# A change to a kernel

A Trainium2 kernel in raw Bass. Each change is traced through the code before it is run; then its result is given, and at the end why.

## The inputs

From the reference program:

~~~python
D_MODEL = 1024
BATCH = 1
SEQ = 256
DEPTH = 1
GRID_W = 64
MEM_LEN = 256
HG_HEADS = 8
HG_DIM = 128
HG_WIDTH = HG_HEADS * HG_DIM
HG_CHUNK = 64
NA_HEADS = 8
NA_DIM = 64
NA_WIDTH = NA_HEADS * NA_DIM
NA_KH = 8
NA_KW = 16
CA_HEADS = 4
CA_DIM = 128
CA_WIDTH = CA_HEADS * CA_DIM
N_BRANCH = 3
D_FF = 2816
CONV_W = 3
EPS = 1e-6
F_FLOOR = 1e-12
MASK_NEG = -1e30
IN_SIZES = (HG_WIDTH,) * 5 + (NA_WIDTH,) * 3 + (CA_WIDTH,) + (D_MODEL,) * N_BRANCH
IN_COLS = sum(IN_SIZES)
DEPTH_2 = 2
N_MIXERS = 2
N_RWKV_LAYERS = (DEPTH_2 + 1) // 2
N_GMLP_LAYERS = DEPTH_2 // 2
N_MEM = 256
RWKV_HEAD = 64
RWKV_HEADS = D_MODEL // RWKV_HEAD
LORA_DECAY = 64
LORA_AAA = 64
LORA_GATE = 160
GN_EPS = 64e-5
GMLP_CHUNK = 128
GMLP_WIDTH = 2 * D_MODEL
GMLP_GROUP_DIM = 128
GMLP_GROUPS = GMLP_WIDTH // GMLP_GROUP_DIM
XATTN_HEADS = 4
XATTN_HEAD_DIM = D_MODEL // XATTN_HEADS
RMS_EPS = 1e-6
_drawn_inputs = setup_inputs
def setup_inputs(seed=0):
    out = dict(first_inputs(seed))
    for name, value in second_inputs(seed + 1).items():
        if name != "x":
            out[name + "_2"] = value
    return out
def setup_inputs(seed=0):
    import zlib
    import numpy as np
    out = dict(_drawn_inputs(seed))
    spreads = {}
    factors = {'norm_mix': 3.487,
     'hg_gnorm': 4.847,
     'na_rpb': 3.557,
     'mem_norm': 8.0,
     'conv_b': 5.129,
     'mem_norm_2': 6.436,
     'xattn_norm_2': 8.0,
     'rwkv_w1_2': 4.467,
     'rwkv_w2_2': 4.595,
     'rwkv_k_k_2': 3.447,
     'rwkv_ln_b_2': 8.0,
     'gmlp_v_norm_2': 6.969,
     'ffn2_norm_2': 3.661,
     'gmlp_b_s_2': 2.883}
    for name, (base, spread) in spreads.items():
        noise = np.random.default_rng([zlib.crc32(name.encode()), seed]).standard_normal(out[name].shape)
        drawn = base * np.exp(spread * noise) if base else spread * noise
        out[name] = __import__('jax').numpy.asarray(drawn.astype(out[name].dtype))
    for name, factor in factors.items():
        out[name] = (out[name] * factor).astype(out[name].dtype)
    return out
~~~

## The kernel

This version passes the check below. Parts that the changes do not touch are left out, as marked.

~~~python
from contextlib import ExitStack
import numpy as np
import concourse.bass as bass
from concourse import mybir
F32 = mybir.dt.float32
F32R = mybir.dt.float32r
I32 = mybir.dt.int32
ALU = mybir.AluOpType
ACT = mybir.ActivationFunctionType
AX = mybir.AxisListType.X
P = 128
D = 1024
KT = D // P
T = 256
TB = T // P
FF = 2816
FIT = FF // 256
FP = KT * T
HG_H, HG_D = 8, 128
NA_H, NA_D, NA_COLS, NA_WIN = 8, 64, 64, 16
# ... lines 21 to 30 left out
BANKS = 4
# ... lines 32 to 62 left out
SEG, BLK = {}, {}
_seg = _blk = 0
for _name, _banks, _blocks in SEGMENTS:
    SEG[_name], BLK[_name] = _seg, _blk
    _seg += _banks
    _blk += _blocks
N_BLK = _blk
OPERAND = {n: i for i, n in enumerate(
    ["mem", "mix0", "hg", "merged", "ffn0", "ffn1", "rw0", "rw1", "rw2", "rw3", "rw4", "rw5", "lora", "rw_o", "mem2",
     "x0", "ffn2", "ffn3", "mix2", "gm0", "gm1", "x1", "ffn4"])}
# ... lines 73 to 84 stand in the diff
rw_t rw_t_sb rw_m rw_m_sb rw_lm rw_y rw_y_sb rw_z rw_z_sb rw_rhs rw_rhs_sb rw_u rw_u_sb rw_ds rw_s rw_yt
rw_yt_sb rw_mean rw_cent rw_sq rw_var rw_varsb rw_std rw_out gm_vnorm gm_vstd gm_vout gm_mask gm_mix gm_mixed
""".split()
class Bag:
    pass
class Link:
    def __init__(self, eng, sem):
        self.eng, self.sem, self.n, self.iv = eng, sem, 0, 0
    def __call__(self, ins):
        self.n += 1
        ins.then_inc(self.sem, 1)
        self.eng.wait_ge(self.sem, self.n + self.iv)
# ... lines 97 to 101 left out
def build(nc, a):
    ctx = ExitStack()
    with ctx:
# ... lines 105 to 114 left out
        t.h, (t.h_r,) = both("h")
        t.sq, (t.sq_r,) = both("sq")
        t.work, (t.work_r,) = both("work")
# ... lines 118 to 120 left out
        t.pages, t.page_r = both("pages", N_PAGES)
        t.page = [t.pages[:, i * FP:(i + 1) * FP] for i in range(N_PAGES)]
        t.const = sb("const", [P, N_CONST])
        t.param = sb("param", [P, N_PARAM])
        t.rstd = sb("rstd", [P, T])
# ... lines 126 to 129 left out
        t.ps = ctx.enter_context(nc.psum_tensor("ps", [P, 8, 512], F32))
# ... lines 131 to 134 left out
        def _(sp):
            load_program(sp, a, t, s)
        @block.tensor
        def _(pe):
            tensor_program(pe, t, s)
        @block.scalar
        def _(act):
            scalar_program(act, a, t, s)
        @block.vector
        def _(dve):
            vector_program(dve, t, s)
        @block.gpsimd
        def _(pool):
# ... lines 148 to 150 left out
def par(t, name, i=0, n=1):
    c = PCOL[name] + i
    return t.param[:, c:c + n]
def tiles(ap, n=KT):
    return ap.rearrange("p (n t) -> p n t", n=n)
def load_program(sp, a, t, s):
    def load(n, slot, first=False):
        if not first:
            sp.wait_ge(s["low_done"], n * 2 - 2)
        src = a.stream[n] if isinstance(n, int) else a.stream[bass.ds(n, 1)].rearrange("a p n -> p (a n)")
# ... lines 161 to 165 left out
        load(n, n, first=True)
    sp.dma_start(t.x[:], a.x_t).then_inc(s["x_in"], 16)
    for row in range(T // NA_COLS):
        part = slice(NA_COLS * (1 - row % 2), NA_COLS * (2 - row % 2))
        dst = t.page[14 + row // 2][part, :].rearrange("p (h r c) -> p h r c", h=NA_H, r=4)
# ... lines 171 to 178 left out
def tensor_program(pe, t, s):
    ps = t.ps
# ... lines 181 to 192 left out
    def up_block(n, bank, b, act, name=None):
        bank_free(n)
        for hf in range(2):
# ... lines 196 to 204 left out
            mm.then_inc(s["piece_done"], 1)
    def token_block(n, bank, b, act, name=None):
        bank_free(n)
        for hf in range(2):
# ... lines 209 to 216 left out
            mm.then_inc(s["piece_done"], 1)
    def half_project(seg, act):
        for n in range(4):
# ... lines 220 to 226 left out
            mm.then_inc(s["piece_done"], 1)
    def project(seg, act, first=0, n=4, groups=1, token=False, name=None):
        n0, b0 = SEG[seg] + first, BLK[seg] + first
        body = token_block if token else up_block
        if groups > 1:
            with pe.Fori(0, groups) as i:
                for k in range(n):
                    body(i * n + (n0 + k), (n0 + k) % BANKS, At(i * n + (b0 + k), b0 + k), act)
            return
        for k in range(n):
            body(n0 + k, (n0 + k) % BANKS, b0 + k, act, None if k else name)
    def operand_part(name, k):
        if name and k % 2 == 0:
            pe.wait_ge(s["op_low"], 4 * OPERAND[name] + (k // 2 + 1))
    def operand(name):
        pe.wait_ge(s["op_low"], 4 * (OPERAND[name] + 1))
    def norm_sum(name):
        for hf in range(2):
            pe.wait_ge(s["norm_part"], 2 * NORM[name] + hf + 1)
            mm = pe.matmul(ps[:, 4, 0:T], cst(t, "ones"), t.work[:, hf * T:(hf + 1) * T], start=hf == 0, stop=hf == 1)
# ... lines 247 to 253 stand in the diff
            hid = hidden_parts(t, buf)
            for k in range(2):
                w = piece(blk, k)
                for j in range(KT):
                    mm = split_mm(ps[:, 4 + j // 2, (j % 2) * T:(j % 2 + 1) * T], [x[:, j * P:(j + 1) * P] for x in w],
# ... lines 259 to 265 stand in the diff
            pe.matmul(ps[:, bank, :], t.zrow[:, :], t.zrow[:, 0:1].broadcast_to([P, 512]), start=True, stop=True,
                      skip_group_check=True)
        with pe.Fori(0, (FIT - 1) // 2) as i:
            for k in range(2):
                r = b + 2 + 3 * k
                for j in range(2):
                    m = n + 2 + 2 * k + j
                    up_block(i * 4 + m, m % BANKS, At(i * 6 + (r + j), r + j), norm_parts)
                down(i * 2 + k, At(i * 6 + (r + 2), r + 2), k)
        last = b + 3 * FIT - 1
        pe.wait_ge(s["hidden_ready"], (f + 1) * FIT)
        parts, hid = (piece(last, 0), piece(last, 1)), hidden_parts(t, 0)
        for j in range(KT):
            for k in range(2):
                mm = split_mm(ps[:, 4 + j // 2, (j % 2) * T:(j % 2 + 1) * T], [x[:, j * P:(j + 1) * P] for x in parts[k]],
                              [x[:, k * T:(k + 1) * T] for x in hid], start=False, stop=False)
            if j % 2:
                mm.then_inc(s["acc_done"], 1)
        pe.wait_ge(s["acc_done"], 4 * (f + 1))
        pe.sem_inc(s["piece_done"], 2)
    def attention(g0, heads, q, k, v, kcs, dcs, dst_rows, bias=None):
        def scores(g):
            h = g - g0
            if g >= 2:
                pe.wait_ge(s["att_exp"], g - 1)
# ... lines 291 to 297 left out
            mm.then_inc(s["att_scores"], 1)
        def turn(g):
            pe.wait_ge(s["att_prob"], g + 1)
# ... lines 301 to 320 left out
                scores(g + 1)
            turn(g)
            mix(g)
    pe.wait_ge(s["consts_in"], 32)
# ... lines 325 to 332 stand in the diff
    project("w_in", norm_parts, first=24, n=2, token=True)
    project("w_in", norm_parts, first=26, n=2)
    project("w_in", norm_parts, first=28, groups=3)
    half = FP // 2
    pe.wait_ge(s["u_evac"], SEG["w_in"] + 28)
# ... lines 338 to 386 left out
    for i, seg in enumerate(("rw_r", "rw_k", "rw_v")):
        project(seg, mix_parts(t, i), name=f"rw{i}")
# ... lines 389 to 392 left out
    first = [[x[k // 4][:, (k % 4) * 256:(k % 4) * 256 + 256] for k in range(KT)] for x in (wh, wl)]
    gate2 = piece(b + 1, 0)
    for bank, i, w in ((4, 3, [[x[:, 0:P] for x in y] for y in first]),
                       (5, 4, [[x[:, 0:P] for x in y] for y in first]),
                       (6, 5, [[x[:, P:] for x in y] for y in first]),
                       (7, 5, [[x[:, k * P:(k + 1) * P] for k in range(KT)] for x in gate2])):
# ... lines 399 to 434 left out
    for q in range(12):
        src = (t.page[9], t.page[5], t.page[6])[q // 4]
# ... lines 437 to 494 left out
    rhs, usb, st = t.page[5][:, 0:1024], t.page[5][:, 1024:], t.page[6][:, 0:1024]
    vt, bt, kt_ = t.page[1], t.page[2], t.page[4]
    def mat(base, c, e, b):
        page = base[c // 4]
# ... lines 499 to 503 left out
    for n_ in range(NCH):
# ... lines 505 to 520 left out
        pe.wait_ge(s["rw_rhs_sb"], 2 * (n_ + 1))
# ... lines 522 to 528 left out
        pe.wait_ge(s["rw_u_sb"], 2 * (n_ + 1))
# ... lines 530 to 548 left out
        pe.wait_ge(s["rw_yt_sb"], q + 1)
        pe.matmul(ps[:, q, :], cst(t, "head_ones"), t.page[8][:, q * 512:(q + 1) * 512],
                  start=True, stop=True).then_inc(s["rw_mean"], 1)
    for q in range(4):
# ... lines 553 to 566 stand in the diff
                  lambda h, c: t.page[14][:, (2 * h + c) * T:(2 * h + c + 1) * T],
                  lambda h, c, mb: t.page[15][:, mb * D + h * XA_D + c * P:mb * D + h * XA_D + (c + 1) * P],
                  2, 2, whole)
        for k in range(4):
            n = SEG[f"xo{i}"] + k
            bank_free(n)
            for hf in range(2):
# ... lines 574 to 583 left out
                mm.then_inc(s["piece_done"], 1)
# ... lines 585 to 623 left out
        self.number, self.first = number, first
# ... lines 625 to 661 left out
def norm_table(t, s):
    x, h, seg = t.x[:, :], t.h[:, :], SEG
    up = lambda n, f: (s["x_up"], 4 * f + 2, 2)
    rows = {
        "mem": (t.page[0], (s["mem_in"], 16, 0), ("mem_norm", 0), t.page[1]),
# ... lines 667 to 673 stand in the diff
        "ffn2": (x, (s["u_evac"], seg["xo0"] + 2, 2), ("ffn2_norm_2", 0), h),
        "ffn3": (x, (s["x_up"], 8 + 2, 2), ("ffn1_norm_2", 8), h),
        "mix2": (x, (s["x_up"], 12 + 2, 2), ("mix_norm_2", 8), h),
        "x1": (x, (s["u_evac"], seg["gm_o"] + 2, 2), ("xattn_norm_2", 8), h),
        "ffn4": (x, (s["u_evac"], seg["xo1"] + 2, 2), ("ffn2_norm_2", 8), h),
# ... lines 679 to 681 left out
def NORM_HIGH(t, name):
    return {"mem": t.page_r[2], "mem2": t.page_r[4]}.get(name, t.sq_r)
def NORM_LOW(t, name):
    return {"mem": t.page_r[1], "mem2": t.page_r[3]}.get(name, t.h_r)
def scalar_program(act, a, t, s):
    ps = t.ps
    norms = norm_table(t, s)
    f = act.activation
    def high(b):
# ... lines 691 to 694 left out
        act.wait_ge(s["raw_in"][b0 % 2], (b0 // 2 + 1) * 16 if isinstance(b, int) else b * 8 + (16 - b0 % 2 * 8))
        for hf in range(2):
            if not isinstance(b, int) or b0 >= 2:
                act.wait_ge(s["piece_done"], b * 2 + (hf - 3))
            f(t.wh[(2 * b0 + hf) % PIECE_SLOTS][:], t.raw[b0 % 2][:, hf * 1024:(hf + 1) * 1024],
              ACT.Copy).then_inc(s["high_done"], 1)
    def highs(seg, first=0, n=4):
        for k in range(n):
            high(BLK[seg] + first + k)
    def operand_high(name, src, dst, ready, width=512):
        for q in range(4):
# ... lines 706 to 726 stand in the diff
        if len(dst.shape) == 3:
            src = src.rearrange("p (b c) -> p b c", b=dst.shape[1])
        f(dst, src, func).then_inc(s["u_evac"], 1)
    def take_run(seg, page, first=0, n=4, func=ACT.Copy):
        for k in range(n):
            high(BLK[seg] + first + k)
            take(SEG[seg] + first + k, (SEG[seg] + first + k) % BANKS, BLK[seg] + first + k,
                 page[:, k * 512:(k + 1) * 512], func)
    def take_groups(seg, page0, first, groups, func=ACT.Copy):
        n0, b0 = SEG[seg] + first, BLK[seg] + first
# ... lines 737 to 742 left out
    def take_tokens(seg, region, width, first=0, n=4, func=ACT.Copy):
        for k in range(n):
            high(BLK[seg] + first + k)
            dst = region.rearrange("p (b c) -> p b c", b=TB)[:, :, k * 256:(k + 1) * 256]
            take(SEG[seg] + first + k, (SEG[seg] + first + k) % BANKS, BLK[seg] + first + k, dst, func)
    def attention(g0, heads, scale, cols, dst):
        def exp(g):
            buf, st = att_buf(t, g), (g % 2) * 8
            act.wait_ge(s["att_max"], g + 1)
            if g >= 2:
                act.wait_ge(s["att_turned"], g - 1)
            for qb in range(TB):
                src = ps[:, 4 + g % 2, qb * 256:(qb + 1) * 256]
                ins = f(buf[:, qb * 256:(qb + 1) * 256], src, ACT.Exp, bias=t.stat[:, st + 2 + qb:st + 3 + qb],
                        scale=scale, accum_out=t.stat[:, st + 4 + qb:st + 5 + qb])
            ins.then_inc(s["att_exp"], 1)
        exp(g0)
        for g in range(g0, g0 + heads):
# ... lines 761 to 765 left out
            f(att_turned(t, g), ps[:, 6, :], ACT.Copy).then_inc(s["att_turned_sb"], 1)
            act.wait_ge(s["att_out"], g + 1)
            out = dst(g - g0)
            rows = slice(out[0], out[1])
            f(out[2], ps[rows, 7, 0:cols], ACT.Copy).then_inc(s["att_high"], 1)
    act.wait_ge(s["consts_in"], 32)
# ... lines 772 to 782 stand in the diff
    take_tokens("w_in", t.page[6][:, 0:1024], 512, first=24, n=2)
    take_run("w_in", t.page[6][:, 1024:2048], first=26, n=2)
    act.wait_ge(s["u_evac"], SEG["w_in"] + 20)
    for src, dst in ((2, 11), (3, 12)):
        f(t.page[dst], t.page[src], ACT.Sigmoid).then_inc(s["hg_sig"], 1)
        f(t.page[src], t.page[src], ACT.Sigmoid, scale=-1.0).then_inc(s["hg_sig"], 1)
    take_groups("w_in", 7, 28, 3, ACT.Sigmoid)
    f(t.page[0], t.page[0], ACT.Silu).then_inc(s["hg_silu"], 1)
    f(t.page[4], t.page[4], ACT.Silu).then_inc(s["hg_silu"], 1)
# ... lines 792 to 807 left out
    for q in range(4):
        c = slice(q * 512, (q + 1) * 512)
        act.wait_ge(s["hg_av"], q + 1)
        f(t.page[5][:, c], ps[:, 4 + q, :], ACT.Copy, scale=HG_D ** -0.5).then_inc(s["hg_o"], 1)
        act.wait_ge(s["hg_o"], q + 1)
        f(t.page[6][:, c], t.page[5][:, c], ACT.Square).then_inc(s["hg_sq"], 1)
# ... lines 814 to 816 left out
    operand_high("hg", t.page[5], t.page_r[6], lambda q: act.wait_ge(s["hg_out"], q + 1))
    highs("hg_o")
    operand_high("merged", t.page[10], t.page_r[11], lambda q: act.wait_ge(s["merged"], q + 1))
    highs("w_out")
    def hidden_high(fi, st, k):
        act.wait_ge(s["hidden_made"], st + (fi * FIT + 1))
# ... lines 823 to 829 stand in the diff
        def two_steps(i, first=False):
            for k in range(2):
                r = b + 2 + 3 * k
                blk = [i * 6 + (r + j) if isinstance(i, int) else At(i * 6 + (r + j), r + j) for j in range(3)]
                step = (i * 2 + (1 + k), i * 4 + (2 + 2 * k), (1 + k) % 2, first and k == 0)
                high(blk[0])
                early(*step)
                high(blk[1])
                late(*step)
                high(blk[2])
        trips = (FIT - 1) // 2
        if fi == 0:
            two_steps(0, first=True)
        last = trips - 1 if fi == N_FFN - 1 else trips
        with act.Fori(int(fi == 0), last) as i:
            two_steps(i)
# ... lines 846 to 857 stand in the diff
            col = tile + (j % 2 + FF // P * (j // 2))
            if isinstance(col, int):
# ... lines 860 to 866 stand in the diff
        f(t.page[k][:, 0:512], t.page[k][:, 0:512], ACT.Gelu_apprx_tanh).then_inc(s["gelu_ready"], 1)
        hidden_high(0, st, k)
    assert SEG["ffn0"] % 2 == 0
    ffn(0, "ffn0", lambda *step: None, conv_middle)
# ... lines 871 to 883 stand in the diff
        if isinstance(step, int):
            operand_high(f"rw{step}", t.page[1 + step], t.page_r[10 + step],
                         lambda q: act.wait_ge(s["rw_mix"], 4 * step + q + 1))
        else:
            k = int(step[1:])
            high(BLK["rw_r"] + k)
            take(None, (SEG["rw_r"] + k) % BANKS, BLK["rw_r"] + k,
                 t.pages[:, 7 * FP + k * 512:7 * FP + (k + 1) * 512])
    highs("lora", n=1)
    act.wait_ge(s["piece_done"], 2 * BLK["lora"] + 3)
# ... lines 894 to 896 left out
    for j in range(2):
        ins = f(t.work[:, (2 + j) * T:(3 + j) * T], ps[:, 6 + j, 0:T], ACT.Sigmoid)
    ins.then_inc(s["lora_mid"], 1)
    act.wait_ge(s["lora_mid"], 1)
    operand_high("lora", t.work[:, 0:1024], t.sq_r[:, 0:1024], lambda q: None, 256)
    for which, name in ((0, "rwkv_w0_2"), (1, "rwkv_a0_2")):
        if which:
            act.wait_ge(s["piece_done"], 2 * BLK["lora"] + 4)
        else:
            act.wait_ge(s["lora_mm"], 1)
        for j in range(KT):
            ins = f(t.page[11 + which][:, j * T:(j + 1) * T], ps[:, 4 + j // 2, (j % 2) * T:(j % 2 + 1) * T],
                    ACT.Sigmoid, bias=par(t, name, j))
        ins.then_inc(s["lora_out"], 1)
    highs("lora", 1, 2)
    act.wait_ge(s["piece_done"], 2 * BLK["lora"] + 6)
    f(t.page[13][:, 0:1024].rearrange("p (a b) -> p a b", a=2), ps[:, 4:6, :], ACT.Copy)
    f(t.page[13][:, 1024:].rearrange("p (a b) -> p a b", a=2), ps[:, 6:8, :], ACT.Copy).then_inc(s["lora_out"], 1)
    for q in range(4):
        c = slice(q * 512, (q + 1) * 512)
        act.wait_ge(s["rw_kk"], q + 1)
        f(t.sq[:, c], t.page[1][:, c], ACT.Square).then_inc(s["rw_kk2"], 1)
# ... lines 919 to 924 left out
    f(t.page[3], t.page[3], ACT.Exp, scale=-RATE).then_inc(s["rw_exp"], 1)
    f(t.page[4], t.page[2], ACT.Exp, scale=RATE).then_inc(s["rw_exp"], 1)
    f(t.page[10], t.page[2], ACT.Exp, scale=-RATE).then_inc(s["rw_exp"], 1)
    for q in range(12):
        dst = (t.page[1], t.page[2], t.page[4])[q // 4]
        b, half = q % 4 // 2, q % 2
        act.wait_ge(s["rw_t"], q + 1)
        f(dst[:, b * D + half * 512:b * D + (half + 1) * 512], ps[:, 4 + q % 4, :], ACT.Copy).then_inc(s["rw_t_sb"], 1)
    for c0 in range(0, KT, 2):
        for lv in range(len(LEVELS) - 1):
            for c in (c0, c0 + 1):
                act.wait_ge(s["rw_y"], inv_at(c, lv) + 1)
                f(inv_buf(t, c).y, ps[:, 4 + 2 * (c % 2), :], ACT.Copy).then_inc(s["rw_y_sb"], 1)
    for n_ in range(NCH):
        po = slice(CH * (n_ % 2), CH * (n_ % 2 + 1))
        act.wait_ge(s["rw_rhs"], n_ + 1)
        f(t.page[5][po, 512:1024], ps[po, 1, :], ACT.Copy, scale=-1.0).then_inc(s["rw_rhs_sb"], 1)
        act.wait_ge(s["rw_u"], n_ + 1)
        f(t.page[5][po, 1536:2048], ps[po, 3, :], ACT.Copy).then_inc(s["rw_u_sb"], 1)
# ... lines 944 to 948 left out
    for q in range(4):
        f(t.page[8][:, q * 512:(q + 1) * 512], ps[:, 4 + q, :], ACT.Copy).then_inc(s["rw_yt_sb"], 1)
    for q in range(4):
        c = slice(q * 512, (q + 1) * 512)
        act.wait_ge(s["rw_cent"], q + 1)
        f(t.sq[:, c], t.page[8][:, c], ACT.Square).then_inc(s["rw_sq"], 1)
    for q in range(4):
        c = slice(q * 512, (q + 1) * 512)
# ... lines 957 to 976 stand in the diff
    v2 = t.pages[:, 2 * FP:4 * FP].rearrange("p (b c) -> p b c", b=TB)
    with act.Fori(0, 2) as i:
        for k in range(4):
            b = At(i * 4 + (BLK["gm_v"] + k), BLK["gm_v"] + k)
            high(b)
            take(None, (SEG["gm_v"] + k) % BANKS, b, v2[:, :, bass.ds(i * 1024 + k * 256, 256)], ACT.Gelu_apprx_tanh)
    act.wait_ge(s["u_evac"], SEG["gm_v"] + 8)
    for b in range(TB):
        ins = f((t.sq, t.work)[b][:, :], t.page[2 + b], ACT.Square, accum_out=t.stat[:, 16 + b:17 + b])
    ins.then_inc(s["gm_vnorm"], 1)
    act.wait_ge(s["gm_vvar"], 1)
    f(t.stat[:, 18:20], t.stat[:, 18:20], ACT.Sqrt).then_inc(s["gm_vstd"], 1)
    for page in range(2):
        operand_high(f"gm{page}", t.page[7 + page], t.page_r[10 + page],
# ... lines 991 to 1000 stand in the diff
    ps = t.ps
    norms = norm_table(t, s)
    link = Link(dve, s["dve_chain"])
    ts, tt, stt = dve.tensor_scalar, dve.tensor_tensor, dve.scalar_tensor_tensor
    def low(b):
        b0 = block0(b) + AHEAD
        if isinstance(b, int) and b0 >= N_BLK:
            return
        b = b + AHEAD
        for hf in range(2):
            i = (2 * b0 + hf) % PIECE_SLOTS
            dve.wait_ge(s["high_done"], b * 2 + (hf + 1))
            tt(t.wl[i][:], t.raw[b0 % 2][:, hf * 1024:(hf + 1) * 1024], t.wh[i][:].bitcast(F32),
               ALU.subtract).then_inc(s["low_done"], 1)
    def lows(seg, first=0, n=4):
        for k in range(n):
            low(BLK[seg] + first + k)
    def low_groups(seg, first, groups):
        with dve.Fori(0, groups) as i:
            for k in range(4):
                low(At(i * 4 + (BLK[seg] + first + k), BLK[seg] + first + k))
    def operand_low(name, src, high, dst, width=512):
        for q in range(4):
# ... lines 1024 to 1054 stand in the diff
            dve.wait_ge(s["acc_done"], 4 * f_ + q + 1)
            stt(t.x[:, c], ps[:, 4 + q, :], scale, t.x[:, c], ALU.mult, ALU.add).then_inc(s["x_up"], 1)
    def attention(g0, heads, scale, cols, dst):
        def pre(g):
            st = (g % 2) * 8
            src = ps[:, 4 + g % 2, :].rearrange("p (b m) -> p b m", b=TB)
            dve.wait_ge(s["att_scores"], g + 1)
            link(dve.tensor_reduce(t.stat[:, st:st + 2], src, AX, ALU.max))
            ts(t.stat[:, st + 2:st + 4], t.stat[:, st:st + 2], -scale, None,
               ALU.mult).then_inc(s["att_max"], 1)
        def low_out(g):
            lo, hi, high_, low_ = dst(g - g0)
            dve.wait_ge(s["att_high"], g + 1)
            tt(low_, ps[lo:hi, 7, 0:cols], high_.bitcast(F32), ALU.subtract).then_inc(s["att_low"], 1)
        pre(g0)
        for g in range(g0, g0 + heads):
            if g + 1 < g0 + heads:
                pre(g + 1)
            st, buf = (g % 2) * 8, att_buf(t, g)
            dve.wait_ge(s["att_exp"], g + 1)
            link(dve.reciprocal(t.stat[:, st + 6:st + 8], t.stat[:, st + 4:st + 6]))
            for qb in range(TB):
                c = slice(qb * 256, (qb + 1) * 256)
                ins = ts(buf[:, c], buf[:, c], t.stat[:, st + 6 + qb:st + 7 + qb], None, ALU.mult)
            ins.then_inc(s["att_prob"], 1)
# ... lines 1080 to 1085 left out
    logits = par(t, "hg_lb_logits", 0, 16)
    tt(t.lb[:, 0:16], logits, logits, ALU.subtract).then_inc(s["lb_zero"], 1)
    norm("mem")
    dve.wait_ge(s["lb_exp"], 1)
    link(dve.reciprocal(t.lb[:, 32:48], t.lb[:, 16:32]))
    link(tt(t.lb[:, 16:32], t.lb[:, 16:32], t.lb[:, 32:48], ALU.mult))
# ... lines 1092 to 1099 stand in the diff
    for d in range(2):
        dve.wait_ge(s["hg_sig"], 2 * d + 1)
        fp = t.page[11 + d]
        for h in range(HG_H):
            c = slice(h * T, (h + 1) * T)
            ins = ts(fp[:, c], fp[:, c], t.lb[:, 16 + 8 * d + h:17 + 8 * d + h], t.lb[:, 8 * d + h:8 * d + h + 1],
# ... lines 1106 to 1110 left out
        for h in range(HG_H):
            c = slice(h * T, (h + 1) * T)
            ins = ts(kp[:, c], kp[:, c], t.lb[:, 16 + 8 * d + h:17 + 8 * d + h], None, ALU.mult)
# ... lines 1114 to 1116 left out
    for d in range(2):
        dve.wait_ge(s["hg_log"], d + 1)
        for h in range(HG_H):
# ... lines 1120 to 1122 left out
            ins = dve.tensor_tensor_scan(c, reset, c, 0.0, ALU.mult, ALU.add)
# ... lines 1124 to 1132 left out
    for seg, gate in (("na_o", 8), ("ca_o", 9)):
        for k in range(4):
# ... lines 1135 to 1138 left out
            dve.wait_ge(s["piece_done"], 2 * BLK[seg] + k + 1)
            dst = t.page[10] if seg == "na_o" else t.work
# ... lines 1141 to 1196 left out
    def keep(i):
        level, hh = HG_STEPS[i]
        half = slice(hh * 1024, (hh + 1) * 1024)
        bank = 4 + 2 * (i % 2)
        dve.wait_ge(s["hg_sc"], i + 1)
        if level in (64, 128):
            dst = t.page[14 if level == 64 else 15][:, half]
            dve.tensor_copy(dst.rearrange("p (a c) -> p a c", a=2), ps[:, bank:bank + 2, :]).then_inc(s["hg_kept"], 1)
        else:
            mask = cst(t, "ident" if level == "same" else f"pair{level}").bitcast(I32)
            dve.copy_predicated(t.page[14][:, half].rearrange("p (n c) -> p n c", n=8),
                                mask.unsqueeze(1).broadcast_to([P, 8, P]),
                                ps[:, bank:bank + 2, :].rearrange("p a (n c) -> p (a n) c", c=P)).then_inc(s["hg_kept"], 1)
# ... lines 1210 to 1231 left out
    for k in range(4):
# ... lines 1233 to 1235 left out
        dve.wait_ge(s["piece_done"], 2 * (BLK["hg_o"] + k) + 2)
        tt(t.work[:, c], ps[:, n % BANKS, :], t.page[7][:, c], ALU.mult).then_inc(s["u_evac"], 1)
        dve.wait_ge(s["u_evac"], n + 1)
        tt(t.page[10][:, c], t.page[10][:, c], t.work[:, c], ALU.add).then_inc(s["merged"], 1)
    operand_low("merged", t.page[10], t.page_r[11], t.page_r[10])
    residual("w_out")
    def hidden(fi, st, k, make):
        if not isinstance(st, int) or st >= 2:
            dve.wait_ge(s["piece_done"], st * 6 + (2 * BLK[f"ffn{fi}"] - 2))
        make(t.work[:, k * 512:(k + 1) * 512])
# ... lines 1246 to 1254 stand in the diff
            for k in range(2):
# ... lines 1256 to 1261 stand in the diff
        trips = (FIT - 1) // 2
        two_steps(0)
        last = trips - 1 if fi == N_FFN - 1 else trips
        with dve.Fori(0, last - 1) as i:
            link.loop(i, 2 * links)
            two_steps_from(i, two_steps)
        link.end(last - 1)
        if last < trips:
            two_steps(last)
# ... lines 1271 to 1311 stand in the diff
    h3, d3 = tiles(t.h[:, :]), tiles(t.page[0])
    tt(d3[:, :, 1:T], h3[:, :, 0:T - 1], h3[:, :, 1:T], ALU.subtract)
    link(ts(d3[:, :, 0:1], h3[:, :, 0:1], -1.0, None, ALU.mult))
    link(dve.memset(t.work[64:P, 0:T], 0.0))
    dve.memset(t.work[0:64, T:2 * T], 0.0).then_inc(s["inner_zero"], 1)
    for step in RW_ORDER:
        if not isinstance(step, int):
            low(BLK["rw_r"] + int(step[1:]))
            continue
        mu = (0, 2, 3, 1, 4, 5)[step]
        for k in range(KT):
            c = slice(k * T, (k + 1) * T)
            ins = stt(t.page[1 + step][:, c], t.page[0][:, c], par(t, "rwkv_mu_2", 8 * mu + k), t.h[:, c],
                      ALU.mult, ALU.add)
            if k % 2:
                ins.then_inc(s["rw_mix"], 1)
# ... lines 1328 to 1332 left out
    dve.wait_ge(s["u_evac"], SEG["rw_o"])
    for k in range(KT):
        c = slice(k * T, (k + 1) * T)
        ins = ts(t.page[1][:, c], t.page[8][:, c], par(t, "rwkv_k_k_2", k), None, ALU.mult)
        if k % 2:
            ins.then_inc(s["rw_kk"], 1)
# ... lines 1339 to 1350 left out
    for k in range(KT):
        c = slice(k * T, (k + 1) * T)
        ins = stt(t.work[:, c], t.page[7][:, c], par(t, "rwkv_r_k_2", k), t.page[8][:, c], ALU.mult, ALU.mult)
    ins.then_inc(s["rw_bonus_in"], 1)
    for k in range(KT):
        c = slice(k * T, (k + 1) * T)
        ins = dve.tensor_tensor_scan(t.page[2][:, c], reset, t.page[11][:, c], 0.0, ALU.mult, ALU.add)
# ... lines 1358 to 1360 left out
    for q in range(4):
        c = slice(q * 512, (q + 1) * 512)
        dve.wait_ge(s["rw_bonus_sum"], q + 1)
        ins = tt(t.page[0][:, c], ps[:, q, :], t.page[9][:, c], ALU.mult)
# ... lines 1365 to 1374 left out
    def matrices(q, j):
        bank = 2 * (q % 2)
# ... lines 1377 to 1396 left out
    for c0 in range(0, KT, 2):
        chunk_matrices(c0)
        chunk_matrices(c0 + 1)
        for lv in range(len(LEVELS) - 1):
            for c in (c0, c0 + 1):
# ... lines 1402 to 1405 left out
                tt(xt, xt, ps[:, 5 + 2 * (c % 2), :], ALU.subtract).then_inc(s["rw_z_sb"], 1)
# ... lines 1407 to 1409 left out
    for n_ in range(NCH):
        po = slice(CH * (n_ % 2), CH * (n_ % 2 + 1))
        dve.wait_ge(s["rw_rhs"], n_ + 1)
        ts(t.page[5][po, 0:512], ps[po, 0, :], -1.0, None, ALU.mult).then_inc(s["rw_rhs_sb"], 1)
        dve.wait_ge(s["rw_u"], n_ + 1)
# ... lines 1415 to 1417 left out
        dve.wait_ge(s["rw_ds"], n_ + 1)
# ... lines 1419 to 1424 left out
    for q in range(4):
        c = slice(q * 512, (q + 1) * 512)
        dve.wait_ge(s["rw_mean"], q + 1)
        stt(t.page[8][:, c], ps[:, q, :], -1.0 / RW_D, t.page[8][:, c], ALU.mult, ALU.add).then_inc(s["rw_cent"], 1)
# ... lines 1429 to 1433 left out
    for q in range(4):
        c = slice(q * 512, (q + 1) * 512)
        dve.wait_ge(s["rw_std"], q + 1)
        link(tt(t.page[8][:, c], t.page[8][:, c], t.page[2][:, c], ALU.mult))
        for k in (2 * q, 2 * q + 1):
            ck = slice(k * T, (k + 1) * T)
            ins = ts(t.page[8][:, ck], t.page[8][:, ck], par(t, "rwkv_ln_w_2", k), par(t, "rwkv_ln_b_2", k),
                     ALU.mult, ALU.add)
        link(ins)
# ... lines 1443 to 1462 stand in the diff
    cols = lambda ap: ap.rearrange("p (g c) -> p g c", g=GM_G)
    tt(cols(t.page[4]), cols(t.page[9]), cst(t, "causal").unsqueeze(1).broadcast_to([P, GM_G, P]),
       ALU.mult).then_inc(s["gm_mask"], 1)
    low_groups("gm_u", 0, 2)
# ... lines 1467 to 1471 left out
    for b in range(TB):
        ins = stt(t.page[2 + b], t.page[2 + b], t.stat[:, 18 + b:19 + b], t.page[6], ALU.mult, ALU.mult)
    ins.then_inc(s["gm_vout"], 1)
    for q in range(8):
# ... lines 1476 to 1478 left out
        ins = tt(tmp.rearrange("p (g b c) -> p g b c", g=2, b=2),
# ... lines 1480 to 1484 left out
    for page in range(2):
        operand_low(f"gm{page}", t.page[7 + page], t.page_r[10 + page], t.page_r[7 + page])
    for q in range(4):
        c = slice(q * 512, (q + 1) * 512)
        lows("gm_o", 2 * q, 2)
# ... lines 1490 to 1496 stand in the diff
    pool.memset(t.zrow[:], 0.0).then_inc(s["zero_row"], 1)
    pool.wait_ge(s["consts_in"], 32)
    pool.wait_ge(s["bias_in"], 16 * 4 * NA_H)
    for page in (14, 15):
        table = t.page[page].rearrange("p (n c) -> p n c", c=NA_COLS)
        window = t.const[:, C_WINDOW:C_WINDOW + NA_COLS].unsqueeze(1).broadcast_to([P, 32, NA_COLS])
        pool.tensor_tensor(table, table, window, ALU.add).then_inc(s["pool_chain"], 1)
        pool.wait_ge(s["pool_chain"], page - 13)
# ... lines 1505 to 1584 left out
    for name, _, n in SEGMENTS:
# ... lines 1586 to 1620 left out
~~~

## The check

Each version is built for the chip and then run in the instruction-level simulator with its race detector on. The run must end, and the outputs must be finite and agree with the reference within bounds. A version can fail by a data race, a semaphore race, a deadlock, NaN or inf, wrong values, a read of memory that it has not written, or a refusal by the build. The simulator fills memory that was never written with NaN and refuses most reads of bytes that still belong to an earlier tile.

## Change 1, to the kernel above

~~~diff
--- before.py
+++ after.py
@@ -73,12 +73,14 @@
 RW_ORDER = [0, 1, "b0", "b1", 2, "b2", "b3", 3, "b4", "b5", 4, "b6", "b7", 5, "b8", "b9", "b10", "b11"]
 NORM = {n: i for i, n in enumerate(
     ["mem", "mix0", "ffn0", "fin0", "ffn1", "mix1", "mem2", "x0", "ffn2", "ffn3", "mix2", "x1", "ffn4", "fin2"])}
+LATE = ("ffn0", "ffn1", "x0", "ffn2", "ffn3", "x1", "ffn4")
+PLAIN = {n: i for i, n in enumerate(n for n in NORM if n not in LATE)}
 XUP = {n: i for i, n in enumerate(
     ["w_out", "ffn0", "ffn1", "rw_o", "xo0", "ffn2", "ffn3", "gm_o", "xo1", "ffn4"])}
 SEM_NAMES = """
 consts_in x_in mem_in mem2_in bias_in rows_in out_done piece_done high_done low_done op_high op_low u_evac
 att_low zero_row inner_zero hidden_made hidden_high att_high norm_sq norm_part acc_done norm_sum norm_var norm_std norm_out x_up
-gate_ready hidden_ready conv_mid gelu_ready dve_chain pool_chain att_scores att_max att_exp att_prob
+gate_ready gate_scaled conv_scaled hidden_ready conv_mid gelu_ready dve_chain pool_chain att_scores att_max att_exp att_prob
 att_turned att_turned_sb att_out lb_zero lb_exp bias_ready conv_done hg_sig hg_silu hg_floor hg_log rw_kk
 rw_zero lora_mm gm_vvar hg_expo hg_exp hg_gh hg_sc hg_kept hg_av hg_o hg_sq hg_var hg_varsb hg_std hg_out
 merged lora_mid lora_out rw_mix rw_act rw_kk2 rw_kksum rw_kkvar rw_bonus_in rw_bonus_sum rw_cum rw_exp rw_dec
@@ -247,7 +249,6 @@
         mm.then_inc(s["norm_sum"], 1)
     norm_parts = (t.sq_r, t.h_r)
     def ffn(f, seg, name):
-        norm_sum(name)
         n, b = SEG[seg], BLK[seg]
         def down(step, blk, buf):
             pe.wait_ge(s["hidden_ready"], step + (f * FIT + 1))
@@ -259,7 +260,9 @@
                                   [x[:, k * T:(k + 1) * T] for x in hid], start=False, stop=False)
                 mm.then_inc(s["piece_done"], 1)
         up_block(n, n % BANKS, b, norm_parts, name)
+        norm_sum(name)
         up_block(n + 1, (n + 1) % BANKS, b + 1, norm_parts)
+        pe.wait_ge(s["norm_var"], NORM[name] + 1)
         if f == 0:
             pe.wait_ge(s["zero_row"], 1)
         for bank in range(4, 8):
@@ -325,8 +328,8 @@
     norm_sum("mem")
     mem_parts = (t.page_r[2], t.page_r[1])
     project("mem_k", mem_parts, n=2, name="mem")
+    norm_sum("mix0")
     project("mem_v", mem_parts, n=2, token=True)
-    norm_sum("mix0")
     project("w_in", norm_parts, name="mix0")
     project("w_in", norm_parts, first=4, token=True)
     project("w_in", norm_parts, first=8, groups=4)
@@ -553,14 +556,16 @@
         pe.wait_ge(s["rw_sq"], q + 1)
         pe.matmul(ps[:, q, :], cst(t, "head_ones"), t.sq[:, q * 512:(q + 1) * 512],
                   start=True, stop=True).then_inc(s["rw_var"], 1)
-    project("rw_o", (t.page_r[10], t.page_r[7]), name="rw_o")
+    project("rw_o", (t.page_r[10], t.page_r[7]), n=2, name="rw_o")
     norm_sum("mem2")
+    project("rw_o", (t.page_r[10], t.page_r[7]), first=2, n=2)
     mem_parts = (t.page_r[4], t.page_r[3])
     project("mem2_k", mem_parts, name="mem2")
     project("mem2_v", mem_parts, token=True)
     def memory_attention(i, name):
+        project(f"xq{i}", norm_parts, n=1, name=name)
         norm_sum(name)
-        project(f"xq{i}", norm_parts, name=name)
+        project(f"xq{i}", norm_parts, first=1, n=3)
         pe.wait_ge(s["u_evac"], SEG[f"xq{i}"] + 4)
         attention(NA_H + CA_H + XA_H * i, XA_H,
                   lambda h, c: t.page[0][:, (2 * h + c) * T:(2 * h + c + 1) * T],
@@ -667,7 +672,7 @@
         "mix0": (x, (s["x_in"], 16, 0), ("norm_mix", 0), h),
         "ffn0": (x, (s["u_evac"], seg["w_out"] + 2, 2), ("norm_ffn", 0), h),
         "fin0": (x, (s["x_up"], 2, 2), ("norm_final", 0), x),
-        "ffn1": (x, (s["norm_out"], KT * NORM["fin0"] + 4, 4), ("ffn1_norm_2", 0), h),
+        "ffn1": (x, (s["norm_out"], KT * PLAIN["fin0"] + 4, 4), ("ffn1_norm_2", 0), h),
         "mix1": (x, (s["x_up"], 4 + 2, 2), ("mix_norm_2", 0), h),
         "mem2": (t.page[3], (s["mem2_in"], 16, 0), ("mem_norm_2", 0), t.page[3]),
         "x0": (x, (s["u_evac"], seg["rw_o"] + 2, 2), ("xattn_norm_2", 0), h),
@@ -706,21 +711,33 @@
             c = slice(q * width, (q + 1) * width)
             ready(q)
             f(dst[:, c], src[:, c], ACT.Copy).then_inc(s["op_high"], 1)
-    def norm_ready(name):
-        return lambda q: act.wait_ge(s["norm_out"], KT * NORM[name] + 2 * (q + 1))
-    def norm(name):
+    def norm_squares(name, dst):
         i = NORM[name]
         src, (sem, first, step), _, _ = norms[name]
         if i:
             act.wait_ge(s["norm_part"], 2 * i)
         for hf in range(2):
             act.wait_ge(sem, first + step * hf)
-            f(t.sq[:, hf * 1024:(hf + 1) * 1024], src[:, hf * 1024:(hf + 1) * 1024], ACT.Square).then_inc(s["norm_sq"], 1)
-        act.wait_ge(s["norm_var"], i + 1)
+            c = slice(hf * 1024, (hf + 1) * 1024)
+            f(dst[:, c], src[:, c], ACT.Square).then_inc(s["norm_sq"], 1)
+    def norm_root(name):
+        act.wait_ge(s["norm_var"], NORM[name] + 1)
         f(t.rstd[:], t.rstd[:], ACT.Sqrt).then_inc(s["norm_std"], 1)
-        if name in OPERAND:
-            dst, out = norms[name][3], NORM_HIGH(t, name)
-            operand_high(name, dst, out, norm_ready(name))
+        if name in OPERAND and name not in LATE:
+            operand_high(name, norms[name][3], NORM_HIGH(t, name),
+                         lambda q: act.wait_ge(s["norm_out"], KT * PLAIN[name] + 2 * (q + 1)))
+    def norm(name):
+        norm_squares(name, t.sq)
+        norm_root(name)
+    def late_norm(name):
+        src, (sem, first, step), gain, _ = norms[name]
+        for q in range(4):
+            act.wait_ge(sem, first + step // 2 * (q - 1))
+            for k in (2 * q, 2 * q + 1):
+                c = slice(k * T, (k + 1) * T)
+                ins = f(t.sq_r[:, c], src[:, c], ACT.Copy, scale=par(t, gain[0], gain[1] + k))
+            ins.then_inc(s["op_high"], 1)
+        norm_squares(name, t.page[12])
     def take(n, bank, b, dst, func=ACT.Copy):
         act.wait_ge(s["piece_done"], b * 2 + 2)
         src = ps[:, bank, :]
@@ -772,11 +789,12 @@
     for b in range(-AHEAD, 0):
         high(b)
     norm("mem")
+    norm_squares("mix0", t.sq)
     act.wait_ge(s["lb_zero"], 1)
     f(t.lb[:, 16:32], t.lb[:, 0:16], ACT.Exp).then_inc(s["lb_exp"], 1)
     take_run("mem_k", t.page[10], n=2)
+    norm_root("mix0")
     take_tokens("mem_v", t.page[10][:, 1024:2048], 512, n=2)
-    norm("mix0")
     take_run("w_in", t.page[0])
     take_tokens("w_in", t.page[1], D, first=4)
     take_groups("w_in", 2, 8, 4)
@@ -823,7 +841,9 @@
         f(hidden_parts(t, k)[0], t.work[:, k * 512:(k + 1) * 512], ACT.Copy).then_inc(s["hidden_high"], 1)
     def ffn(fi, seg, early, late):
         b = BLK[seg]
+        late_norm(seg)
         high(b)
+        norm_root(seg)
         early(0, 0, 0, True)
         high(b + 1)
         late(0, 0, 0, True)
@@ -846,12 +866,9 @@
         if last < trips:
             two_steps(last)
         high(b + 3 * FIT - 1)
-    norm("ffn0")
     cw, cb = PCOL["conv_w"] + 44, PCOL["conv_b"]
     def conv_middle(st, tile, k, first):
-        bank = (SEG["ffn0"] + 2 * k) % BANKS
-        act.wait_ge(s["piece_done"], 2 * BLK["ffn0"] + 4 if isinstance(st, int) and st == 0
-                    else st * 6 + (2 * BLK["ffn0"] + 2))
+        act.wait_ge(s["conv_scaled"], st + 1)
         if not first:
             act.wait_ge(s["hidden_made"], st - 1)
         for j in range(4):
@@ -860,7 +877,7 @@
                 w, bias = t.param[:, cw + col:cw + col + 1], t.param[:, cb + col:cb + col + 1]
             else:
                 w, bias = t.param[:, bass.ds(col + cw, 1)], t.param[:, bass.ds(col + cb, 1)]
-            ins = f(t.page[k][:, j * T:(j + 1) * T], ps[:, bank + j // 2, (j % 2) * T:(j % 2 + 1) * T],
+            ins = f(t.page[k][:, j * T:(j + 1) * T], t.page[13][:, k * 1024 + j * T:k * 1024 + (j + 1) * T],
                     ACT.Identity, scale=w, bias=bias)
         ins.then_inc(s["conv_mid"], 1)
         act.wait_ge(s["conv_done"], st + 1)
@@ -871,13 +888,10 @@
     norm("fin0")
     def swiglu(fi, seg):
         def gate(st, tile, k, first):
-            act.wait_ge(s["piece_done"], 2 * BLK[seg] + 2 if isinstance(st, int) and st == 0
-                        else st * 6 + 2 * BLK[seg])
-            act.wait_ge(s["u_evac"], st * 2 + (SEG[seg] - 2))
-            f(t.work[:, 1024 + k * 512:1536 + k * 512], ps[:, (SEG[seg] + 2 * k) % BANKS, :],
-              ACT.Silu).then_inc(s["gate_ready"], 1)
+            act.wait_ge(s["gate_scaled"], st + ((fi - 1) * FIT + 1))
+            gate_ = t.work[:, 1024 + k * 512:1536 + k * 512]
+            f(gate_, gate_, ACT.Silu).then_inc(s["gate_ready"], 1)
         ffn(fi, seg, gate, lambda st, tile, k, first: hidden_high(fi, st, k))
-    norm("ffn1")
     swiglu(1, "ffn1")
     norm("mix1")
     for step in RW_ORDER:
@@ -957,20 +971,22 @@
         act.wait_ge(s["rw_varsb"], q + 1)
         f(t.page[2][:, c], t.page[2][:, c], ACT.Sqrt).then_inc(s["rw_std"], 1)
     operand_high("rw_o", t.page[7], t.page_r[10], lambda q: act.wait_ge(s["rw_out"], q + 1))
-    highs("rw_o")
-    norm("mem2")
+    norm_squares("mem2", t.sq)
+    highs("rw_o", n=2)
+    norm_root("mem2")
+    highs("rw_o", 2, 2)
     take_run("mem2_k", t.page[14])
     take_tokens("mem2_v", t.page[15], D)
     def memory_attention(i):
-        norm(f"x{i}")
-        take_run(f"xq{i}", t.page[0])
+        late_norm(f"x{i}")
+        highs(f"xq{i}", n=1)
+        norm_root(f"x{i}")
+        highs(f"xq{i}", 1, 3)
         attention(NA_H + CA_H + XA_H * i, XA_H, XA_D ** -0.5, 2 * T,
                   lambda h: (0, P, t.page_r[2][:, h * 512:(h + 1) * 512]))
         highs(f"xo{i}")
     memory_attention(0)
-    norm("ffn2")
     swiglu(2, "ffn2")
-    norm("ffn3")
     swiglu(3, "ffn3")
     norm("mix2")
     take_groups("gm_u", 0, 0, 2, ACT.Gelu_apprx_tanh)
@@ -991,10 +1007,9 @@
                      lambda q: act.wait_ge(s["gm_mixed"], 4 * page + q + 1))
     highs("gm_o", n=8)
     memory_attention(1)
-    norm("ffn4")
     swiglu(4, "ffn4")
     norm("fin2")
-    act.wait_ge(s["norm_out"], KT * len(NORM))
+    act.wait_ge(s["norm_out"], KT * len(PLAIN))
     act.dma_start(a.out, t.h[:, :]).then_inc(s["out_done"], 16)
     act.wait_ge(s["out_done"], 16)
 def vector_program(dve, t, s):
@@ -1024,31 +1039,49 @@
             c = slice(q * width, (q + 1) * width)
             dve.wait_ge(s["op_high"], 4 * OPERAND[name] + q + 1)
             tt(dst[:, c], src[:, c], high[:, c].bitcast(F32), ALU.subtract).then_inc(s["op_low"], 1)
-    def norm(name):
-        i = NORM[name]
-        src, _, gain, dst = norms[name]
+    def norm_parts(name, squares):
         for hf in range(2):
-            dve.wait_ge(s["norm_sq"], 2 * i + hf + 1)
+            dve.wait_ge(s["norm_sq"], 2 * NORM[name] + hf + 1)
             dve.tensor_reduce(t.work[:, hf * T:(hf + 1) * T],
-                              t.sq[:, hf * 1024:(hf + 1) * 1024].rearrange("p (k t) -> p t k", k=4), AX,
+                              squares[:, hf * 1024:(hf + 1) * 1024].rearrange("p (k t) -> p t k", k=4), AX,
                               ALU.add).then_inc(s["norm_part"], 1)
-        dve.wait_ge(s["norm_sum"], i + 1)
+    def norm_variance(name):
+        dve.wait_ge(s["norm_sum"], NORM[name] + 1)
         link(ts(t.rstd[:], ps[:, 4, 0:T], 1.0 / D, EPS, ALU.mult, ALU.add))
         dve.reciprocal(t.rstd[:], t.rstd[:]).then_inc(s["norm_var"], 1)
-        dve.wait_ge(s["norm_std"], i + 1)
+    def norm_scale(name):
+        norm_variance(name)
+        src, _, gain, dst = norms[name]
+        dve.wait_ge(s["norm_std"], NORM[name] + 1)
         for k in range(KT):
             c = slice(k * T, (k + 1) * T)
             stt(dst[:, c], src[:, c], par(t, gain[0], gain[1] + k), t.rstd[:],
                 ALU.mult, ALU.mult).then_inc(s["norm_out"], 1)
         if name in OPERAND:
             operand_low(name, dst, NORM_HIGH(t, name), NORM_LOW(t, name))
-    def residual(seg):
-        for k in range(4):
-            n = SEG[seg] + k
+    def norm(name):
+        norm_parts(name, t.sq)
+        norm_scale(name)
+    def late_norm(name):
+        src, _, gain, _ = norms[name]
+        for q in range(4):
+            dve.wait_ge(s["op_high"], 4 * OPERAND[name] + q + 1)
+            for k in (2 * q, 2 * q + 1):
+                c = slice(k * T, (k + 1) * T)
+                ins = stt(t.h_r[:, c], src[:, c], par(t, gain[0], gain[1] + k), t.sq_r[:, c].bitcast(F32),
+                          ALU.mult, ALU.subtract)
+            ins.then_inc(s["op_low"], 1)
+        norm_parts(name, t.page[12])
+    def scaled(out, in_, n):
+        return tt(out.rearrange("p (n t) -> p n t", n=n), in_,
+                  t.rstd[:, :].unsqueeze(1).broadcast_to([P, n, T]), ALU.mult)
+    def residual(seg, first=0, n=4):
+        for k in range(first, first + n):
+            n_ = SEG[seg] + k
             low(BLK[seg] + k)
             dve.wait_ge(s["piece_done"], 2 * (BLK[seg] + k) + 2)
             c = slice(k * 512, (k + 1) * 512)
-            tt(t.x[:, c], ps[:, n % BANKS, :], t.x[:, c], ALU.add).then_inc(s["u_evac"], 1)
+            tt(t.x[:, c], ps[:, n_ % BANKS, :], t.x[:, c], ALU.add).then_inc(s["u_evac"], 1)
     def ffn_residual(f_, scale):
         for q in range(4):
             c = slice(q * 512, (q + 1) * 512)
@@ -1092,8 +1125,10 @@
     link(tt(t.lb[:, 0:16], t.lb[:, 16:32], t.lb[:, 16:32], ALU.subtract))
     link(ts(t.lb[:, 0:16], t.lb[:, 0:16], 0.0, 1.0, ALU.max, ALU.min))
     link(ts(t.lb[:, 16:32], t.lb[:, 0:16], -1.0, 1.0, ALU.mult, ALU.add))
-    lows("mem_k", n=4)
-    norm("mix0")
+    norm_parts("mix0", t.sq)
+    lows("mem_k", n=2)
+    norm_scale("mix0")
+    lows("mem_k", 2, 2)
     lows("w_in", n=8)
     low_groups("w_in", 8, 4)
     lows("w_in", 24, 4)
@@ -1246,9 +1281,13 @@
         dve.wait_ge(s["hidden_high"], st + (fi * FIT + 1))
         high_, low_ = hidden_parts(t, k)
         tt(low_, t.work[:, k * 512:(k + 1) * 512], high_.bitcast(F32), ALU.subtract).then_inc(s["hidden_ready"], 1)
-    def ffn(fi, seg, step, links):
+    def ffn(fi, seg, early, step, links):
         b = BLK[seg]
+        late_norm(seg)
         low(b)
+        norm_variance(seg)
+        dve.wait_ge(s["norm_std"], NORM[seg] + 1)
+        early(0, 0)
         low(b + 1)
         step(0, 0, 0)
         def two_steps(i):
@@ -1256,6 +1295,7 @@
                 r = b + 2 + 3 * k
                 blk = [i * 6 + (r + j) if isinstance(i, int) else At(i * 6 + (r + j), r + j) for j in range(3)]
                 low(blk[0])
+                early(i * 2 + (1 + k), (1 + k) % 2)
                 low(blk[1])
                 step(i * 2 + (1 + k), i * 4 + (2 + 2 * k), (1 + k) % 2)
                 low(blk[2])
@@ -1271,41 +1311,52 @@
         low(b + 3 * FIT - 1)
     def two_steps_from(i, two_steps):
         two_steps(i + 1)
-    norm("ffn0")
     def conv_step(st, tile, k):
         bank = (SEG["ffn0"] + 2 * k) % BANKS
+        u4 = t.page[13][:, k * 1024:(k + 1) * 1024]
+        dve.wait_ge(s["piece_done"], 2 * BLK["ffn0"] + 4 if isinstance(st, int) and st == 0
+                    else st * 6 + (2 * BLK["ffn0"] + 2))
+        for j in range(2):
+            ins = scaled(u4[:, j * 512:(j + 1) * 512], ps[:, bank + j, :].rearrange("p (n t) -> p n t", n=2), 2)
+            ins.then_inc(s["u_evac"], 1)
+        dve.wait_ge(s["u_evac"], st * 2 + (SEG["ffn0"] + 2))
+        dve.sem_inc(s["conv_scaled"], 1)
         dve.wait_ge(s["conv_mid"], st + 1)
         for tap in (0, 2):
             for j in range(4):
                 col = tile + (j % 2 + FF // P * (j // 2)) + (PCOL["conv_w"] + 44 * tap)
                 w = t.param[:, col:col + 1] if isinstance(col, int) else t.param[:, bass.ds(col, 1)]
-                u = ps[:, bank + j // 2, (j % 2) * T:(j % 2 + 1) * T]
+                u = u4[:, j * T:(j + 1) * T]
                 c = t.page[k][:, j * T:(j + 1) * T]
                 o, i_ = (c[:, 1:T], u[:, 0:T - 1]) if tap == 0 else (c[:, 0:T - 1], u[:, 1:T])
                 ins = stt(o, i_, w, o, ALU.mult, ALU.add)
             link(ins)
         dve.sem_inc(s["conv_done"], 1)
-        dve.sem_inc(s["u_evac"], 2)
         dve.wait_ge(s["gelu_ready"], st + 1)
         hidden(0, st, k, lambda out: tt(out, t.page[k][:, 0:512], t.page[k][:, 512:1024],
                                         ALU.mult).then_inc(s["hidden_made"], 1))
-    ffn(0, "ffn0", conv_step, 2)
+    ffn(0, "ffn0", lambda st, k: None, conv_step, 2)
     ffn_residual(0, 1.0)
     norm("fin0")
     def swiglu(fi, seg):
         n0, b = SEG[seg], BLK[seg]
+        def gate_scale(st, k):
+            dve.wait_ge(s["piece_done"], 2 * b + 2 if isinstance(st, int) and st == 0
+                        else st * 6 + 2 * b)
+            scaled(t.work[:, 1024 + k * 512:1536 + k * 512],
+                   ps[:, (n0 + 2 * k) % BANKS, :].rearrange("p (n t) -> p n t", n=2), 2).then_inc(s["gate_scaled"], 1)
         def step(st, tile, k):
+            gate = t.work[:, 1024 + k * 512:1536 + k * 512]
+            dve.wait_ge(s["gate_ready"], st + ((fi - 1) * FIT + 1))
+            link(scaled(gate, gate.rearrange("p (n t) -> p n t", n=2), 2))
             def make(out):
-                dve.wait_ge(s["gate_ready"], st + ((fi - 1) * FIT + 1))
                 dve.wait_ge(s["piece_done"], 2 * b + 4 if isinstance(st, int) and st == 0 else st * 6 + (2 * b + 2))
-                tt(out, ps[:, (n0 + 2 * k + 1) % BANKS, :], t.work[:, 1024 + k * 512:1536 + k * 512],
-                   ALU.mult).then_inc(s["hidden_made"], 1)
+                tt(out, ps[:, (n0 + 2 * k + 1) % BANKS, :], gate, ALU.mult).then_inc(s["hidden_made"], 1)
                 dve.wait_ge(s["hidden_made"], st + (fi * FIT + 1))
                 dve.sem_inc(s["u_evac"], 2)
             hidden(fi, st, k, make)
-        ffn(fi, seg, step, 0)
+        ffn(fi, seg, gate_scale, step, 1)
         ffn_residual(fi, 0.5)
-    norm("ffn1")
     swiglu(1, "ffn1")
     norm("mix1")
     dve.wait_ge(s["norm_out"], KT * (NORM["mix1"] + 1))
@@ -1443,20 +1494,29 @@
         link(tt(t.page[8][:, c], t.page[8][:, c], t.page[0][:, c], ALU.add))
         tt(t.page[7][:, c], t.page[8][:, c], t.page[13][:, c], ALU.mult).then_inc(s["rw_out"], 1)
     operand_low("rw_o", t.page[7], t.page_r[10], t.page_r[7])
-    residual("rw_o")
-    norm("mem2")
+    norm_parts("mem2", t.sq)
+    residual("rw_o", 0, 2)
+    norm_scale("mem2")
+    residual("rw_o", 2, 2)
     lows("mem2_k")
     lows("mem2_v")
     def memory_attention(i):
-        norm(f"x{i}")
-        lows(f"xq{i}")
+        late_norm(f"x{i}")
+        lows(f"xq{i}", n=1)
+        norm_variance(f"x{i}")
+        dve.wait_ge(s["norm_std"], NORM[f"x{i}"] + 1)
+        for k in range(4):
+            if k:
+                low(BLK[f"xq{i}"] + k)
+            dve.wait_ge(s["piece_done"], 2 * (BLK[f"xq{i}"] + k) + 2)
+            scaled(t.page[0][:, k * 512:(k + 1) * 512],
+                   ps[:, (SEG[f"xq{i}"] + k) % BANKS, :].rearrange("p (n t) -> p n t", n=2),
+                   2).then_inc(s["u_evac"], 1)
         attention(NA_H + CA_H + XA_H * i, XA_H, XA_D ** -0.5, 512,
                   lambda h: (0, P, t.page_r[2][:, h * 512:(h + 1) * 512], t.page_r[1][:, h * 512:(h + 1) * 512]))
         residual(f"xo{i}")
     memory_attention(0)
-    norm("ffn2")
     swiglu(2, "ffn2")
-    norm("ffn3")
     swiglu(3, "ffn3")
     norm("mix2")
     dve.wait_ge(s["rows_in"], 48)
@@ -1490,7 +1550,6 @@
         dve.wait_ge(s["piece_done"], 2 * (BLK["gm_o"] + 2 * q) + 4)
         tt(t.x[:, c], ps[:, (SEG["gm_o"] + q) % BANKS, :], t.x[:, c], ALU.add).then_inc(s["u_evac"], 1)
     memory_attention(1)
-    norm("ffn4")
     swiglu(4, "ffn4")
     norm("fin2")
 def pool_program(pool, t, s):
~~~

### Trace

1. Hunks in order.
 - Names: adds `LATE` (7 norms) and `PLAIN` (the other norms renumbered), plus semaphores `gate_scaled` and `conv_scaled`.
 - PE `ffn`: `norm_sum(name)` moves after the first `up_block`; a `norm_var` wait precedes the zeroing of banks 4-7.
 - PE mem_k/mem_v: `norm_sum("mix0")` moves between them.
 - PE rw_o and xq: split around `norm_sum`.
 - `norm_table`: the ffn1 threshold uses `PLAIN["fin0"]`.
 - ACT: norm split into `norm_squares`/`norm_root`; `late_norm` writes `t.sq_r` and squares into page 12.
 - ACT bodies: mem/mix0 interleaved, the conv reads page 13, the gate runs in place in `t.work`, the mem2 and xq orders change, and the final wait becomes `KT * len(PLAIN)`.
 - DVE: norm split; `late_norm` writes `t.h_r`; `scaled` multiplies PSUM by `t.rstd`; `residual` gets a range.
 - DVE bodies: mix0 interleaved, `early` steps added to `ffn`, `conv_step` copies u into page 13, `gate_scale` added, links for swiglu go 0 to 1, mem2 and xq reordered, norm calls removed.

2. Numbering. `NORM`: mem 0, mix0 1, ffn0 2, fin0 3, ffn1 4, mix1 5, mem2 6, x0 7, ffn2 8, ffn3 9, mix2 10, x1 11, ffn4 12, fin2 13. `PLAIN`: mem 0, mix0 1, fin0 2, mix1 3, mem2 4, mix2 5, fin2 6. `norm_sq`, `norm_part`, `norm_sum`, `norm_var` and `norm_std` still advance in every norm, so their `NORM` indices hold. `norm_out` is now incremented only in `norm_scale`, 8 times per plain norm.

3. mem/mix0 interleave. ACT `norm_squares("mix0", t.sq)` waits `norm_part` >= 2, so mem's reductions of `t.sq` are over. DVE `norm_parts("mix0")` rewrites `t.work[:, 0:512]`; had PE finished reading it for mem? `norm_variance("mem")` waited `norm_sum` >= 1, which closes that. PE rewrites bank 4 only after mem_k, which needs mem's `op_low`, issued on DVE after the read of bank 4. Cycle check: DVE's `lb_exp` wait is met by ACT after the mix0 squares; DVE's `norm_sum` >= 2 needs PE past mem_k. The body of `bank_free` and the AHEAD value are left out, but two mem_k blocks being preloaded is consistent with `for b in range(-AHEAD, 0)`. ACT's `norm_root` waits on `norm_var`, after both mem_k takes. No cycle appears in the printed lines.

4. Late norm for ffn0. The table gives `first = seg["w_out"] + 2`, step 2; `first + step // 2 * (q - 1)` gives w_out+1, +2, +3, +4 for q = 0..3, one residual quarter each. For ffn1, first is 8*2+4 = 20, step 4, hence 18, 20, 22, 24: exactly two tiles per q above the 16 of mem and mix0, and fin0 ends at 24. Does `t.sq_r` get overwritten while fin0's squares are still reduced? The 18 is reached after `norm_parts("fin0")` on DVE, so that is ordered. The page 12 squares wait `norm_part`, and DVE reads them under `norm_sq`. The gain is an ACT scale pointer, a legal form.

5. PE/ACT/DVE order in `ffn`. PE: first `up_block` needs `op_low`, then `norm_sum`. ACT: `late_norm`, `high(b)`, `norm_root`. DVE: `late_norm`, `low(b)`, `norm_variance`, wait `norm_std`. DVE needs `norm_sum`, PE needs `norm_part`, which `norm_parts(name, t.page[12])` issued before `low(b)`. `norm_sum` precedes the second `up_block`, so that block's weights are not needed yet. Bank 4 is zeroed by PE only after `norm_var`, signalled by the reciprocal following the linked read of bank 4. The order is sound.

6. conv_step, st = 0, k = 0: waits `piece_done` 2*BLK+4 and reads banks 0 and 1 (SEG is even) into page 13 columns 0:1024; two `u_evac` increments, a wait at SEG+2, then `conv_scaled` = 1. ACT waits st+1 = 1. At st = 2 the same half of page 13 is rewritten; ACT's read for st = 0 finished before `conv_mid` 1, which DVE waited for, and the DVE taps were linked. Last step st = 10: `conv_scaled` 11. The counts agree. Operands are one PSUM tensor and one SBUF tensor, within the one-PSUM-input limit the Trainium skill's PSUM page states.

7. swiglu, fi = 1: `gate_scaled` target is st + 0*11 + 1. DVE writes `t.work[:, 1024 + k*512 ...]`, ACT applies Silu in place, DVE waits `gate_ready`, multiplies by `rstd` again under one link, then `make` reads it. Links per two steps: 2, matching `link.loop(i, 2 * links)` with links = 1. The rewrite at st = 2 follows `hidden_made` for st = 0, which DVE waited for. Cycle test for a step: ACT `high(blk0)`, gate, `high(blk1)`; DVE `low(blk0)`, `gate_scale`, `low(blk1)`. PE's first block of the step needs neither blk1 nor its low. The step proceeds.

8. Other `norm_out` waits. ACT operand waits use `KT * PLAIN[name]`; the final one is 8*7 = 56. One remains in printed context, on DVE right after `norm("mix1")`: `dve.wait_ge(s["norm_out"], KT * (NORM["mix1"] + 1))`. Its target is 8*(5+1) = 48. What has been incremented by then? mem 8, mix0 16, fin0 24, mix1 32; ffn0 and ffn1 used `late_norm`, which issues none. Does anyone else add 16? The printed increment is `ALU.mult, ALU.mult).then_inc(s["norm_out"], 1)` inside `norm_scale`, on DVE. The next ones belong to mem2 (40) and mix2 (48), both later on this same DVE queue, behind the wait. The value stays at 32 and DVE stops for ever.

9. Could omitted lines supply the difference? The old code reached exactly 48 here (6 norms of 8), so no hidden increment existed, and the diff adds none. The other engines then stall: ACT's rw mix operands wait `rw_mix`, issued by DVE after this point, and PE waits on `op_low` for rw0. No loop end or reset lies before the wait.

10. Remaining places. mem2: `norm_parts` before `residual("rw_o", 0, 2)`, with the PE sum after two rw_o blocks, is consistent in counts. xq: DVE evacuates with `u_evac`, four increments matching PE's `SEG + 4`. Both lie beyond the stall.

11. Weighing. Nothing traced before mix1 shows a race or wrong count, though some lines there are left out. The stale target 48 against a reachable 32 holds on every schedule, so the forecast is a hang of the vector queue after the mix1 norm, with PE and ACT following it.

Verdict before the run: it deadlocks (chance of passing: 2 in 100).

### Result

The version deadlocked.

~~~text
DeadlockException: Deadlock detected!
simulate(): machine quiescent with 72 timeline(s) still parked — deadlock:
  core 0 I-10952: parked on SemWait { wait: SyncWait { sync_type: semaphore, id: 169, ant_name: Some("rw_mix"), wait_mode: sem_ge_imm, wait_value: Some(1), wait_reg: None }, receive_overhead_ns: 8 }
  core 0 I-13929: parked on SemWait { wait: SyncWait { sync_type: semaphore, id: 125, ant_name: Some("norm_out"), wait_mode: sem_ge_imm, wait_value: Some(48), wait_reg: None }, receive_overhead_ns: 7 }
[cut]
~~~

## Trying a fix

Step 8 of the trace found this fault. The `norm_out` line of the message, parked on 48, is the vector queue's `KT * (NORM["mix1"] + 1)` against a reachable 32. The `rw_mix` line, parked on 1, is the scalar queue starved behind it. The message is cut after these two.

~~~diff
--- before.py
+++ after.py
@@ -1360,5 +1360,5 @@
     swiglu(1, "ffn1")
     norm("mix1")
-    dve.wait_ge(s["norm_out"], KT * (NORM["mix1"] + 1))
+    dve.wait_ge(s["norm_out"], KT * (PLAIN["mix1"] + 1))
     h3, d3 = tiles(t.h[:, :]), tiles(t.page[0])
     tt(d3[:, :, 1:T], h3[:, :, 0:T - 1], h3[:, :, 1:T], ALU.subtract)
~~~

`PLAIN["mix1"]` is 3, so the wait asks for 32, which exactly counts the eight writes of each of mem, mix0, fin0 and mix1; all of `t.h` is then complete before the differences are taken. The other printed `norm_out` waits already use `PLAIN`. The remaining risk is what the hang hid: page 12 or 13 clashing with a left-out use, the split mem2 and xq orders, or a stale wait in left-out lines. The printed counts there agree, so a pass is likely. Chance of passing: 82 in 100.

The patched version passed the check.

The run confirms that with a target of 32 the vector queue passes mix1 and the whole kernel ends with outputs within bounds; the patched version was not run on a chip. The patch cures the fault. It gives up no overlap and no part of the change, since the wait still covers all eight of mix1's writes. The pass also bears out the forecast's view that the hang hid no second fault that this check finds.

## Why change 1 failed

The rule comes from the code: a count that is never lowered must be able to reach a wait's target by increments that do not themselves stand behind that wait. Before the change all six norms up to mix1 incremented `norm_out` eight times each, which made 48 right. A chip would hang as well (not run): the Trainium skill's page on debugging hangs names unsatisfiable semaphore waits as a cause.

The trace in hindsight. Step 8 decided it, and the result confirms both it and the stall of `rw_mix` in step 9. Recounted, the `PLAIN` indices, the 18 to 24 thresholds of ffn1 and the link counts hold. One supporting line is false as written: step 9 says that no loop end lies before the wait, but the `dve.Fori` loops and `link.end(last - 1)` of ffn0 and ffn1 run before it; no printed `norm_out` increment is in those loops, so the count of 32 stands. Step 9 also infers too much from the old version: a wait for at least 48 that passes does not show that the left-out lines hold no increment. It is the queue parked on 48 that shows they did not supply the missing 16. Step 6's "reads banks 0 and 1 (SEG is even)" is not derived: an even start allows 2 and 3 too, and `SEGMENTS` is left out; nothing hangs on it. Step 3 rested on the left-out AHEAD and `bank_free`. The patched version, with that one target corrected, passed, so the simulator found no fault in the late norms or in the mem2 and xq order; that settles nothing about a chip.

To carry over. When some calls stop incrementing a shared semaphore and the rest are renumbered, recompute every wait on it, including ones the diff shows only as context, against the increments that can precede it.
